# A change to a kernel

A Trainium2 kernel in Tile for eight cores. Each change is traced through the code before it is run; then its result is given, and at the end why.

## The inputs

From the reference program:

~~~python
D_MODEL = 1024
BATCH = 1
SEQ = 2048
DEPTH = 1
GRID_W = 64
CTX_LEN = 256
N_HEADS = 16
N_KV_HEADS = 4
HEAD_DIM = D_MODEL // N_HEADS
Q_GROUP = N_HEADS // N_KV_HEADS
WINDOW = 128
BLOCK = 128
ROPE_THETA = 10000.0
N_POOL_GROUPS = 4
POOL_WINDOWS = (2, 4, 8, 16)
POOL_WIDTH = D_MODEL // 2
POOL_GROUP_DIM = POOL_WIDTH // N_POOL_GROUPS
Q_WIDTH = N_HEADS * HEAD_DIM
KV_WIDTH = N_KV_HEADS * HEAD_DIM
N_BRANCHES = 2
GATE_WIDTH = N_BRANCHES * D_MODEL
IN_WIDTH = Q_WIDTH + 2 * KV_WIDTH + POOL_WIDTH + GATE_WIDTH
D_FF = 4 * D_MODEL
N_MOD = 6
ALPHA = (2.0 * DEPTH) ** 0.25
BETA = (8.0 * DEPTH) ** -0.25
LN_EPS = 1e-6
NEG_INF = -1e30
kernel_name = "hybrid_pool_swa_dit_block"
_first_inputs = setup_float32
_narrow_inputs = setup_float32
~~~

The reference program's inputs, by name, type and shape, before any split over the cores:

~~~text
x: bfloat16 [1, 2048, 1024]
c: bfloat16 [1, 1024]
ctx: bfloat16 [1, 256, 1024]
c_ctx: bfloat16 [1024]
w_ada: bfloat16 [1, 1024, 6144]
b_ada: bfloat16 [1, 6144]
w_in: bfloat16 [1, 1024, 4096]
w_attn_branch: bfloat16 [1, 1024, 1024]
w_pool: bfloat16 [1, 4, 128, 256]
pool_scale: bfloat16 [1, 1024]
attn_sink: bfloat16 [1, 16]
w_out: bfloat16 [1, 1024, 1024]
ln1_g: bfloat16 [1, 1024]
ln1_b: bfloat16 [1, 1024]
w_mlp_in: bfloat16 [1, 1024, 4096]
w_mlp_out: bfloat16 [1, 4096, 1024]
ln2_g: bfloat16 [1, 1024]
ln2_b: bfloat16 [1, 1024]
~~~

## The kernel

This version passes the check below.

~~~python
import math
import ml_dtypes
import numpy as np
import concourse.bass as bass
from concourse import mybir
F32 = mybir.dt.float32
BF = mybir.dt.bfloat16
ACT = mybir.ActivationFunctionType
OP = mybir.AluOpType
ET = mybir.EngineType
D = 1024
ALPHA = 2.0 ** 0.25
EPS = 1e-6
NC = 8
ROWS = 256
GROUPS = [list(range(NC))]
def input_shard_spec():
    return {}
def _tables():
    bf = ml_dtypes.bfloat16
    d = np.arange(128) % 64
    half, dd = d // 32, d % 32
    inv = 1.0 / (10000.0 ** ((dd % 16) / 16.0))
    sign = np.where(dd < 16, -1.0, 1.0)
    cs = np.zeros((NC, 128, 2, 512), np.float64)
    for p in range(NC):
        pos = np.clip(np.arange(512) + p * ROWS - 128, 0, 2047)
        coord = np.where(half[:, None] == 0, (pos // 64)[None], (pos % 64)[None])
        ang = coord * inv[:, None]
        cs[p, :, 0] = np.cos(ang)
        cs[p, :, 1] = np.sin(ang) * sign[:, None]
    sq = np.zeros((128, 2, 128))
    sq[:, 0] = np.eye(128)
    partner = np.where(dd < 16, np.arange(128) + 16, np.arange(128) - 16)
    sq[partner, 1, np.arange(128)] = 1.0
    j, i = np.arange(128)[:, None], np.arange(128)[None]
    mk = np.zeros((NC, 128, 2, 2, 128))
    mk[:, :, :, 0] = (j >= i)[None, :, None]
    mk[:, :, :, 1] = (j <= i)[None, :, None]
    mk[0, :, 0, 0] = 0.0
    mk[NC - 1, :, 1, 1] = 0.0
    ic = np.zeros((NC, 4, ROWS))
    t = np.arange(2048)
    for g, w in enumerate((2, 4, 8, 16)):
        cnt = np.clip(t + w // 2, 0, 2048) - np.clip(t - w // 2, 0, 2048)
        ic[:, g] = (1.0 / cnt).reshape(NC, ROWS)
    fl = np.ones((NC, 2))
    fl[0, 0] = 0.0
    fl[NC - 1, 1] = 0.0
    sel = np.zeros((8, 8, 128))
    for r in range(8):
        sel[r, r] = 1.0
    return dict(
        cs=cs.astype(bf), sq=sq.astype(bf), mk=mk.astype(bf), ic=ic.astype(bf),
        fl=fl.astype(np.float32), sel=sel.astype(bf), id16=np.eye(16, dtype=np.float32),
    )
def kernel(tc, ins, outs):
    nc = tc.nc
    out = outs[0]
    T = {k: nc.inline_tensor(v, name="tbl_" + k) for k, v in _tables().items()}
    pid = nc.sync.partition_id()
    x, ctx = ins["x"], ins["ctx"]
    xt = x[0].rearrange("(n p) d -> n p d", p=128)
    w_ada, w_in = ins["w_ada"][0], ins["w_in"][0]
    w_ab, w_pool, w_out = ins["w_attn_branch"][0], ins["w_pool"][0], ins["w_out"][0]
    w1, w2 = ins["w_mlp_in"][0], ins["w_mlp_out"][0]
    from contextlib import ExitStack
    es = ExitStack()
    with es:
        const = es.enter_context(tc.sbuf_pool(name="const", bufs=1))
        ring = es.enter_context(tc.sbuf_pool(name="ring", bufs=10))
        small = es.enter_context(tc.sbuf_pool(name="small", bufs=4))
        mid = es.enter_context(tc.sbuf_pool(name="mid", bufs=1))
        psum = es.enter_context(tc.psum_pool(name="psum", bufs=4))
        psz = es.enter_context(tc.psum_pool(name="psz", bufs=2))
        def acc(name="acc"):
            return psum.tile([128, 512], F32, name=name, tag="acc")
        cT = const.tile([128, 8, 2], BF, name="cT")
        nc.scalar.dma_start(out=cT[:, :, 0], in_=ins["c"][0].rearrange("(p j) -> p j", j=8))
        nc.scalar.dma_start(out=cT[:, :, 1], in_=ins["c_ctx"].rearrange("(p j) -> p j", j=8))
        wa_v = w_ada.rearrange("(p j) n -> p j n", j=8)
        wa1 = ring.tile([128, 8, 512], BF, name="wa1", tag="ring")
        nc.sync.dma_start(out=wa1[:, :, 0:256], in_=wa_v[:, :, bass.ds(pid * 256, 256)])
        bada1 = const.tile([2, 256], BF, name="bada1")
        b_ada = ins["b_ada"]
        nc.sync.dma_start(out=bada1[:], in_=b_ada[0:1, bass.ds(pid * 256, 256)].to_broadcast([2, 256]))
        sq = const.tile([128, 2, 128], BF, name="sq")
        nc.scalar.dma_start(out=sq[:], in_=T["sq"][:])
        ident = sq[:, 0, :]
        id16 = const.tile([16, 16], F32, name="id16")
        nc.scalar.dma_start(out=id16[:], in_=T["id16"][:])
        x_own = const.tile([128, 2, D], BF, name="x_own")
        nc.sync.dma_start(out=x_own[:], in_=x[0, bass.ds(pid * ROWS, ROWS), :].rearrange("(n p) d -> p n d", p=128))
        early_cm = tc.sbuf_pool(name="early", bufs=1)
        early = early_cm.__enter__()
        xh = early.tile([128, 2, D], BF, name="xh")
        cx = early.tile([128, 2, D], BF, name="cx")
        nc.scalar.dma_start(out=cx[:], in_=ctx[0].rearrange("(n p) d -> p n d", p=128))
        first = tc.manual_schedule(engines={ET.PE, ET.DVE, ET.Activation})
        first.__enter__()
        wz = const.tile([128, 512], BF, name="wz")
        nc.vector.memset(wz[:], 0.0)
        mhalf = const.tile([128, 1], F32, name="mhalf")
        nc.vector.memset(mhalf[:], -0.5)
        def warm(n):
            for _ in range(n):
                w_ = acc("warm")
                nc.tensor.matmul(w_[:], wz[:, 0:128], wz[:], start=True, stop=True)
        th = small.tile([128, 16], F32, name="th", bufs=1)
        nc.scalar.activation(th[:], cT[:].rearrange("p j c -> p (j c)"), ACT.Tanh, scale=0.5)
        sc = const.tile([128, 8, 2], BF, name="sc")
        thx = small.tile([128, 16], F32, name="thx", bufs=1)
        nc.vector.scalar_tensor_tensor(thx[:], th[:], 1.0, cT[:].rearrange("p j c -> p (j c)"), OP.add, OP.mult)
        nc.vector.tensor_scalar(sc[:].rearrange("p j c -> p (j c)"), thx[:], 0.5, None, OP.mult)
        m1 = const.tile([2, 256], F32, name="m1")
        warm(12)
        pm = acc("pm1")
        for j in range(8):
            nc.tensor.matmul(pm[0:2, 0:256], sc[:, j, :], wa1[:, j, 0:256], start=(j == 0), stop=(j == 7))
        m1_add = nc.vector.tensor_tensor(m1[:], pm[0:2, 0:256], bada1[:], OP.add)
        g1all = const.tile([16, 256], F32, name="g1all")
        with tc.collective(replica_groups=GROUPS, shared_outs=[g1all[:]], sems=1) as cc:
            inc = cc.remote_dma_broadcast_einops(g1all[:], m1[:], remote_sem=cc.sems[0], repeat="R p f -> S (R p) f")
            cc.wait_inc(cc.sems[0], inc, acquire=[g1all[:]])
        first_load = []
        def load(dst, src):
            d = nc.sync.dma_start(out=dst, in_=src)
            if not first_load:
                tc.add_manual_dep(d.ins, m1_add.ins.name, mybir.DependencyInfo(mybir.DependencyClass.Sync, mybir.DependencyReason.DATA), reason="after the exchange's source")
                first_load.append(d)
            else:
                tc.add_manual_dep(d.ins, first_load[0].ins.name, mybir.DependencyInfo(mybir.DependencyClass.NoSync, mybir.DependencyReason.DATA), reason="queue order")
            return d
        def load_ring(src, name):
            t = ring.tile([128, 8, 512], BF, name=name, tag="ring")
            load(t[:], src)
            return t
        def win(cols):
            return w_in.rearrange("(k p) n -> p k n", p=128)[:, :, cols]
        def load_g(i):
            return load_ring(win(slice(2048 + i * 512, 2560 + i * 512)), f"w_g{i}")
        def regroup(i, raw_q):
            t_ = ring.tile([128, 8, 512], BF, name=f"w_q{i}", tag="ring")
            for k in range(8):
                nc.vector.tensor_copy(t_[:, k, :].rearrange("p (j hh d) -> p hh j d", j=4, hh=2), raw_q[:, k, :].rearrange("p (hh j d) -> p hh j d", hh=2, j=4))
            return t_
        w_kv = load_ring(win(slice(1024, 1536)), "w_kv")
        w_g = [load_g(0)]
        load(xh[:, 0, :], xt[bass.ds((pid * 2 + 15) % 16, 1)][0])
        load(xh[:, 1, :], xt[bass.ds((pid * 2 + 2) % 16, 1)][0])
        cs = const.tile([128, 2, 512], BF, name="cs")
        load(cs[:], T["cs"][bass.ds(pid, 1)])
        w_qr = [load_ring(win(slice(0, 512)), "w_qr0")]
        w_g.append(load_g(1))
        w_qr.append(load_ring(win(slice(512, 1024)), "w_qr1"))
        mk = const.tile([128, 2, 2, 128], BF, name="mk")
        load(mk[:], T["mk"][bass.ds(pid, 1)])
        sink = const.tile([128, 16], F32, name="sink")
        sinkb = const.tile([128, 16], BF, name="sinkb")
        load(sinkb[:], ins["attn_sink"][0:1, :].to_broadcast([128, 16]))
        def ln_stats(src, eps=EPS):
            st = small.tile([128, 2, 6], F32, name="st")
            for h in range(2):
                nc.vector.bn_stats(st[:, h, :], src[:, h * 512:h * 512 + 512])
            mv = small.tile([128, 2], F32, name="mv")
            nc.vector.bn_aggr(mv[:], st[:].rearrange("p a b -> p (a b)"))
            rs = small.tile([128, 1], F32, name="rs")
            ve = small.tile([128, 1], F32, name="ve")
            nc.vector.tensor_scalar(ve[:], mv[:, 1:2], eps, None, OP.add)
            nc.gpsimd.tensor_tensor(rs[:], ve[:], mhalf[:], OP.pow)
            return mv, rs
        uT = early.tile([128, 8, 512], BF, name="uT")
        ucT = early.tile([128, 8, 256], BF, name="ucT")
        def norms(srcs):
            xns = []
            stats = [ln_stats(src) for src in srcs]
            for src, (mv, rs) in zip(srcs, stats):
                xn = early.tile([128, D], BF, name="xn", bufs=2)
                nc.vector.tensor_scalar(xn[:], src, mv[:, 0:1], rs[:], OP.subtract, OP.mult)
                xns.append(xn)
            return xns
        def transposes(xns):
            tp = psz.tile([128, 8, 256], BF, name="tp", tag="z")
            for i, xn in enumerate(xns):
                for k in range(8):
                    nc.tensor.transpose(tp[:, k, i * 128:i * 128 + 128], xn[:, k * 128:k * 128 + 128], ident)
            return tp
        def modulate(tp, dst, c):
            for k in range(8):
                s_, b_ = modc[:, c, 1, k:k + 1], modc[:, c, 0, k:k + 1]
                if k % 2:
                    nc.scalar.activation(dst(k), tp(k), ACT.Identity, bias=b_, scale=s_)
                else:
                    nc.vector.tensor_scalar(dst(k), tp(k), s_, b_, OP.mult, OP.add)
        xn_o = norms([x_own[:, i, :] for i in range(2)])
        tp_o = transposes(xn_o)
        warm(4)
        pt = acc("pt1")
        for j in range(2):
            nc.tensor.matmul(pt[:, j * 16:j * 16 + 16], g1all[:, j * 128:j * 128 + 128], id16[:], start=True, stop=True)
        modc = const.tile([128, 2, 2, 8], F32, name="modc")
        pv1 = pt[:, 0:32].rearrange("p (j s r c) -> p c s r j", j=2, s=2, r=4, c=2)
        for c in range(2):
            nc.vector.tensor_copy(modc[:, c, 0, :].rearrange("p (r j) -> p r j", j=2), pv1[:, c, 0])
            nc.vector.tensor_scalar(modc[:, c, 1, :].rearrange("p (r j) -> p r j", j=2), pv1[:, c, 1], 1.0, None, OP.add)
        modulate(lambda k: tp_o[:, k, :], lambda k: uT[:, k, 128:384], 0)
        kT = mid.tile([128, 2, 512], BF, name="kT")
        kcT = mid.tile([128, 2, 256], BF, name="kcT")
        vt = mid.tile([128, 6, 4, 66], BF, name="vt", tag="hT0")
        nc.vector.memset(vt[:, :, :, 64:65], 1.0)
        qT = mid.tile([128, 2, 2, 4, 128], BF, name="qT")
        tg = mid.tile([128, 16, ROWS], BF, name="tg", tag="hT1")
        def proj2(lhs, rhs, name):
            ps = acc(name)
            for c in range(2):
                for k in range(8):
                    nc.tensor.matmul(ps[:, c * 256:c * 256 + 256], lhs(c, k), rhs(k), start=(k == 0), stop=(k == 7))
            return ps
        def v_proj(lhs, i):
            ps = acc("pv")
            for k in range(8):
                nc.tensor.matmul(ps[:, 0:256], lhs(k), w_kv[:, k, 256:512], start=(k == 0), stop=(k == 7))
            nc.scalar.activation(vt[:, i, :, 0:64], ps[:, 0:256].rearrange("p (h d) -> p h d", h=4), ACT.Copy)
        def rope_raw(ps):
            raw = mid.tile([128, 512], BF, name="raw", bufs=3)
            nc.scalar.activation(raw[:], ps[:], ACT.Copy)
            return raw
        def rope_perm(raw):
            pp = acc("prm")
            nc.tensor.matmul(pp[:], sq[:, 1, :], raw[:], start=True, stop=True)
            return pp
        def rope_mix(raw, pp, cos, sin, split, dst, src4):
            t2 = mid.tile([128, 512], BF, name="t2", bufs=2)
            nc.vector.tensor_tensor(split(raw[:]), split(raw[:]), cos, OP.mult)
            nc.vector.tensor_tensor(split(t2[:]), split(pp[:]), sin, OP.mult)
            nc.vector.tensor_tensor(dst, src4(raw[:]), src4(t2[:]), OP.add)
        wk = lambda c, k: w_kv[:, k, c * 128:c * 128 + 128]
        csv = cs[:].rearrange("p a (s t) -> p a s t", s=4)
        def gate_pair(i):
            ps = acc("pg")
            for c2 in range(2):
                c = i * 2 + c2
                for k in range(8):
                    nc.tensor.matmul(ps[:, c2 * 256:c2 * 256 + 256], w_g[c // 4][:, k, (c % 4) * 128:(c % 4) * 128 + 128], uT[:, k, 128:384], start=(k == 0), stop=(k == 7))
            nc.scalar.activation(tg[:, i * 2:i * 2 + 2, :].rearrange("p c t -> p (c t)"), ps[:], ACT.Tanh, scale=0.5)
        two = "p (c t) -> p c t"
        ps = proj2(wk, lambda k: uT[:, k, 128:384], "pk")
        raw_ko = rope_raw(ps)
        for i in (1, 2):
            v_proj(lambda k, i=i: uT[:, k, i * 128:i * 128 + 128], i)
        xn_c = norms([cx[:, i, :] for i in range(2)])
        gate_pair(0)
        pp_ko = rope_perm(raw_ko)
        tp_c = transposes(xn_c)
        modulate(lambda k: tp_c[:, k, :], lambda k: ucT[:, k, :], 1)
        gate_pair(1)
        bc = lambda a: a.unsqueeze(1).to_broadcast([128, 2, 256])
        rope_mix(raw_ko, pp_ko, bc(cs[:, 0, 128:384]), bc(cs[:, 1, 128:384]), lambda v: v.rearrange(two, c=2), kT[:, :, 128:384], lambda v: v.rearrange(two, c=2))
        xn_h = norms([xh[:, i, :] for i in range(2)])
        ps = proj2(wk, lambda k: ucT[:, k, :], "pkc")
        nc.scalar.activation(kcT[:].rearrange("p c t -> p (c t)"), ps[:], ACT.Copy)
        for i in range(2):
            v_proj(lambda k, i=i: ucT[:, k, i * 128:i * 128 + 128], 4 + i)
        uhT = lambda k: uT[:, k, :].rearrange("p (s t) -> p s t", s=4)[:, 0::3, :]
        tp_h = transposes(xn_h)
        modulate(lambda k: tp_h[:, k, :].rearrange("p (s t) -> p s t", s=2), uhT, 0)
        w_q = [regroup(0, w_qr[0])]
        csq = cs[:, :, 128:384].unsqueeze(2).to_broadcast([128, 2, 2, 256])
        def q_proj(kp, jj):
            ps = proj2(lambda c, k: w_q[kp][:, k, (jj * 2 + c) * 128:(jj * 2 + c) * 128 + 128], lambda k: uT[:, k, 128:384], "pq")
            return rope_raw(ps)
        def q_fin(kp, jj, raw, pp):
            rope_mix(raw, pp, csq[:, 0], csq[:, 1], lambda v: v.rearrange("p (j t) -> p j t", j=2), qT[:, kp, :, jj * 2:jj * 2 + 2, :], lambda v: v.rearrange("p (j t q) -> p t j q", j=2, t=2))
        w_q_raw = []
        raw0 = q_proj(0, 0)
        raw1 = q_proj(0, 1)
        pp0 = rope_perm(raw0)
        ps = proj2(wk, uhT, "pkh")
        raw_kh = rope_raw(ps)
        q_fin(0, 0, raw0, pp0)
        pp1 = rope_perm(raw1)
        for i in (0, 3):
            v_proj(lambda k, i=i: uT[:, k, i * 128:i * 128 + 128], i)
        q_fin(0, 1, raw1, pp1)
        pp_kh = rope_perm(raw_kh)
        w_q.append(regroup(1, w_qr[1]))
        gate_pair(2)
        kv5 = "p (c s t) -> p c s t"
        bh = lambda a: a.unsqueeze(1).to_broadcast([128, 2, 2, 128])
        f5 = lambda v: v.rearrange(kv5, c=2, s=2)
        kdst = kT[:].rearrange("p c (s t) -> p c s t", s=4)[:, :, 0::3, :]
        t2h = mid.tile([128, 512], BF, name="t2", bufs=2)
        for c in range(2):
            cc_ = slice(c * 256, c * 256 + 256)
            hv = lambda v: v[:, cc_].rearrange("p (s t) -> p s t", s=2)
            nc.vector.tensor_tensor(hv(raw_kh), hv(raw_kh), csv[:, 0, 0::3, :], OP.mult)
            nc.vector.tensor_tensor(hv(t2h), hv(pp_kh), csv[:, 1, 0::3, :], OP.mult)
            nc.vector.tensor_tensor(kdst[:, c], hv(raw_kh), hv(t2h), OP.add)
        nc.vector.tensor_scalar(sink[:], sinkb[:], 80.0, None, OP.min)
        nc.scalar.activation(sink[:], sink[:], ACT.Exp)
        gate_pair(3)
        raw0 = q_proj(1, 0)
        raw1 = q_proj(1, 1)
        pp0 = rope_perm(raw0)
        q_fin(1, 0, raw0, pp0)
        first.__exit__(None, None, None)
        second = tc.manual_schedule(engines={ET.PE})
        second.__enter__()
        w_p = load_ring(win(slice(1536, 2048)), "w_p")
        wa2 = load_ring(wa_v[:, :, bass.ds(pid * 512 + 2048, 512)], "wa2")
        bada2 = const.tile([1, 512], BF, name="bada2")
        load(bada2[:], b_ada[0:1, bass.ds(pid * 512 + 2048, 512)])
        fl = const.tile([128, 2], F32, name="fl")
        load(fl[:], T["fl"][bass.ds(pid, 1)].to_broadcast([128, 2]))
        ic = const.tile([128, 4, ROWS], BF, name="ic")
        load(ic[:].rearrange("p g t -> p (g t)"), T["ic"][bass.ds(pid, 1)].rearrange("o g t -> o (g t)").to_broadcast([128, 4 * ROWS]))
        w_g.append(load_g(2))
        w_g.append(load_g(3))
        sel = const.tile([8, 8, 128], BF, name="sel")
        load(sel[:], T["sel"][:])
        w_pl = const.tile([128, 4, 256], BF, name="w_pl")
        load(w_pl[:], w_pool.rearrange("g c d -> c g d"))
        ps_col = const.tile([128, 8], BF, name="ps_col")
        load(ps_col[:], ins["pool_scale"][0].rearrange("(k p) -> p k", p=128))
        w_abt = [load_ring(w_ab.rearrange("(k p) n -> p k n", p=128)[:, :, i * 512:i * 512 + 512], f"w_ab{i}") for i in range(2)]
        w_ot = [load_ring(w_out.rearrange("(k p) n -> p k n", p=128)[:, :, i * 512:i * 512 + 512], f"w_o{i}") for i in range(2)]
        lnb = {}
        for nm in ("ln1_g", "ln1_b", "ln2_g", "ln2_b"):
            lnb[nm] = const.tile([128, D], BF, name=nm)
            load(lnb[nm][:], ins[nm][0:1, :].to_broadcast([128, D]))
        attnT = mid.tile([128, 8, ROWS], BF, name="attnT")
        ao = mid.tile([128, 2, 16, 64], BF, name="ao")
        den = mid.tile([128, 2, 16], F32, name="den")
        rec = mid.tile([128, 2, 16], F32, name="rec")
        NE = 272
        pe = mid.tile([128, 4, NE], BF, name="pe")
        s2 = mid.tile([128, 4, NE], BF, name="s2")
        s4 = mid.tile([128, 3, NE], BF, name="s4")
        pooled = mid.tile([128, 4, ROWS], BF, name="pooled")
        psf = const.tile([128, 8], F32, name="psf")
        m2 = const.tile([1, 512], F32, name="m2")
        g2all = const.tile([8, 512], F32, name="g2all")
        mod2 = const.tile([128, 2, 8], F32, name="mod2")
        g2bf = const.tile([8, 512], BF, name="g2bf")
        gb = const.tile([128, 2, D], BF, name="gb")
        def p_proj(g):
            ps = acc("pp")
            for k in range(8):
                nc.tensor.matmul(ps[:, 0:NE], w_p[:, k, g * 128:g * 128 + 128], uT[:, k, 120:120 + NE], start=(k == 0), stop=(k == 7))
            nc.vector.tensor_copy(pe[:, g, :], ps[:, 0:NE])
        def pooling():
            nc.vector.tensor_scalar(pe[:, :, 0:8], pe[:, :, 0:8], fl[:, 0:1], None, OP.mult)
            nc.vector.tensor_scalar(pe[:, :, 264:272], pe[:, :, 264:272], fl[:, 1:2], None, OP.mult)
            nc.vector.tensor_tensor(s2[:, :, 0:271], pe[:, :, 0:271], pe[:, :, 1:272], OP.add)
            nc.vector.tensor_tensor(pooled[:, 0, :], s2[:, 0, 7:263], ic[:, 0, :], OP.mult)
            nc.vector.tensor_tensor(s4[:, :, 0:269], s2[:, 1:4, 0:269], s2[:, 1:4, 2:271], OP.add)
            nc.vector.tensor_tensor(pooled[:, 1, :], s4[:, 0, 6:262], ic[:, 1, :], OP.mult)
            nc.vector.tensor_tensor(s2[:, 2:4, 0:265], s4[:, 1:3, 0:265], s4[:, 1:3, 4:269], OP.add)
            nc.vector.tensor_tensor(pooled[:, 2, :], s2[:, 2, 4:260], ic[:, 2, :], OP.mult)
            nc.vector.tensor_tensor(s4[:, 2, 0:257], s2[:, 3, 0:257], s2[:, 3, 8:265], OP.add)
            nc.vector.tensor_tensor(pooled[:, 3, :], s4[:, 2, 0:256], ic[:, 3, :], OP.mult)
            nc.vector.tensor_tensor(pooled[:], pooled[:], pe[:, :, 8:264], OP.subtract)
        def mod2_send():
            pm = acc("pm2")
            for j in range(8):
                nc.tensor.matmul(pm[0:1, :], sc[:, j, 0:1], wa2[:, j, :], start=(j == 0), stop=(j == 7))
            nc.vector.tensor_tensor(m2[:], pm[0:1, :], bada2[:], OP.add)
            with tc.collective(replica_groups=GROUPS, shared_outs=[g2all[:]], sems=1) as cc:
                inc = cc.remote_dma_broadcast_einops(g2all[:], m2[:], remote_sem=cc.sems[0], repeat="R p f -> S (R p) f")
                cc.wait_inc(cc.sems[0], inc, acquire=[g2all[:]])
        def mod2_use():
            pt = acc("pt2")
            for j in range(4):
                nc.tensor.matmul(pt[:, j * 8:j * 8 + 8], g2all[:, j * 128:j * 128 + 128], id16[0:8, 0:8], start=True, stop=True)
            pv2 = pt[:, 0:32].rearrange("p (j s r) -> p s r j", j=4, s=4, r=2)
            nc.vector.tensor_copy(mod2[:, 0, :].rearrange("p (r j) -> p r j", j=4), pv2[:, 1])
            nc.vector.tensor_scalar(mod2[:, 1, :].rearrange("p (r j) -> p r j", j=4), pv2[:, 2], 1.0, None, OP.add)
            nc.vector.tensor_copy(g2bf[:], g2all[:])
            for gi, (r0, f) in enumerate(((0, 0.5 / ALPHA), (6, 1.0 / ALPHA))):
                for h in range(2):
                    pb = acc("pb")
                    nc.tensor.matmul(pb[:], sel[:, r0 + h, :], g2bf[:], start=True, stop=True)
                    nc.vector.tensor_scalar(gb[:, gi, h * 512:h * 512 + 512], pb[:], f, None, OP.mult)
            for i in range(2):
                for k in range(8):
                    nc.vector.tensor_tensor(w_ot[i][:, k, :], w_ot[i][:, k, :], gb[:, 0, i * 512:i * 512 + 512], OP.mult)
        def pool_gate(c):
            nc.vector.tensor_scalar(tg[:, 8 + c, :], tg[:, 8 + c, :], 1.0, psf[:, c:c + 1], OP.add, OP.mult)
        def pool_out(c2):
            pl = acc("ppl")
            for c1 in range(2):
                c = c2 * 2 + c1
                nc.tensor.matmul(pl[:, c1 * 256:c1 * 256 + 256], w_pl[:, c // 2, (c % 2) * 128:(c % 2) * 128 + 128], pooled[:, c // 2, :], start=True, stop=True)
            d_ = tg[:, 8 + c2 * 2:10 + c2 * 2, :].rearrange("p c t -> p (c t)")
            nc.vector.tensor_tensor(d_, pl[:], d_, OP.mult)
        def psf_cast():
            nc.vector.tensor_copy(psf[:], ps_col[:])
        def scores(t, kp, kt):
            sps = psz.tile([128, 2, 512], F32, name="sps", tag="z")
            for b in range(2):
                sl = slice(b * 64, b * 64 + 64)
                if kt < 3:
                    kk = kT[sl, kp, (t + kt) * 128:(t + kt) * 128 + 128]
                else:
                    kk = kcT[sl, kp, (kt - 3) * 128:(kt - 3) * 128 + 128]
                nc.tensor.matmul(sps[:, b, :], kk, qT[sl, kp, t].rearrange("p j q -> p (j q)"), start=True, stop=True)
            pt_ = mid.tile([128, 2, 512], BF, name="pt_", bufs=8)
            nc.scalar.activation(pt_[:], sps[:], ACT.Exp, scale=0.125)
            if kt in (0, 2):
                mv_ = pt_[:].rearrange("p b (j q) -> p (b j) q", j=4)
                mb = mk[:, t, kt // 2, :].unsqueeze(1).to_broadcast([128, 8, 128])
                nc.vector.tensor_tensor(mv_, mv_, mb, OP.mult)
            return pt_
        def weighted(t, kp, b, pts):
            kv = kp * 2 + b
            pa = acc("pa")
            for j in range(4):
                for n, kt in enumerate(KTS):
                    vi = t + kt if kt < 3 else kt + 1
                    nc.tensor.matmul(pa[:, j * 65:j * 65 + 65], pts[kt][:, b, j * 128:j * 128 + 128], vt[:, vi, kv, 0:65], start=(n == 0), stop=(n == 4))
            pav = pa[:, 0:260].rearrange("p (j e) -> p j e", j=4)
            hs = slice(kv * 4, kv * 4 + 4)
            nc.vector.tensor_tensor(den[:, t, hs], pav[:, :, 64], sink[:, hs], OP.add)
            nc.vector.reciprocal(rec[:, t, hs], den[:, t, hs])
            nc.vector.tensor_tensor(ao[:, t, hs, :], pav[:, :, 0:64], rec[:, t, hs].unsqueeze(2).to_broadcast([128, 4, 64]), OP.mult)
        KTS = (0, 2, 1, 3, 4)
        from functools import partial
        fill = [lambda: q_fin(1, 1, raw1, rope_perm(raw1)), partial(p_proj, 0), partial(p_proj, 1), partial(p_proj, 2), partial(p_proj, 3), pooling, mod2_send, partial(gate_pair, 4), psf_cast, partial(gate_pair, 5), partial(gate_pair, 6), partial(gate_pair, 7), mod2_use]
        fill += [partial(pool_gate, c) for c in range(8)]
        fill += [partial(pool_out, c) for c in range(4)]
        pe_fill = [f for f in fill]
        def next_fill(n=1):
            for _ in range(n):
                if pe_fill:
                    pe_fill.pop(0)()
        prev = None
        for t in range(2):
            for kp in range(2):
                pts = {}
                for n, kt in enumerate(KTS):
                    pts[kt] = scores(t, kp, kt)
                    if n == 1 and prev is not None:
                        weighted(*prev[:2], 0, prev[2])
                    elif n == 2 and prev is not None:
                        weighted(*prev[:2], 1, prev[2])
                    else:
                        next_fill()
                prev = (t, kp, pts)
        next_fill(2)
        for b in range(2):
            weighted(*prev[:2], b, prev[2])
        next_fill(100)
        early_cm.__exit__(None, None, None)
        late = es.enter_context(tc.sbuf_pool(name="late", bufs=1, reuse_waits="tile"))
        mT = mid.tile([128, 8, ROWS], BF, name="mT")
        x1 = late.tile([128, 2, D], BF, name="x1")
        u2T = late.tile([128, 8, ROWS], BF, name="u2T")
        tps = {}
        def attn_t(t):
            tpa = acc_bf("tpa")
            for k in range(8):
                nc.tensor.transpose(tpa[:, k, :], ao[:, t, 2 * k:2 * k + 2, :].rearrange("p h d -> p (h d)"), ident)
            nc.scalar.activation(attnT[:, :, t * 128:t * 128 + 128], tpa[:], ACT.Copy)
        def merge(t, f):
            tcol = slice(t * 128, t * 128 + 128)
            pa = acc("pad")
            for c4 in range(4):
                for k in range(8):
                    nc.tensor.matmul(pa[:, c4 * 128:c4 * 128 + 128], w_abt[f][:, k, c4 * 128:c4 * 128 + 128], attnT[:, k, tcol], start=(k == 0), stop=(k == 7))
            ma = mid.tile([128, 4, 128], BF, name="ma", bufs=2)
            nc.vector.scalar_tensor_tensor(ma[:], tg[:, f * 4:f * 4 + 4, tcol], 1.0, pa[:].rearrange("p (c t) -> p c t", c=4), OP.add, OP.mult)
            nc.vector.tensor_tensor(mT[:, f * 4:f * 4 + 4, tcol], ma[:], tg[:, 8 + f * 4:12 + f * 4, tcol], OP.add)
        def out_proj(t):
            tcol = slice(t * 128, t * 128 + 128)
            z = psz.tile([128, 2, 512], F32, name="z1", tag="z")
            for n in range(2):
                nc.tensor.matmul(z[:, n, :], ident, x_own[:, t, n * 512:n * 512 + 512], start=True, stop=False)
                for k in range(8):
                    nc.tensor.matmul(z[:, n, :], mT[:, k, tcol], w_ot[n][:, k, :], start=False, stop=(k == 7))
            mv, rs = ln_stats(z[:].rearrange("p a b -> p (a b)"), eps=EPS / ALPHA ** 2)
            nm_ = small.tile([128, 1], F32, name="nmr")
            nc.vector.scalar_tensor_tensor(nm_[:], mv[:, 0:1], -1.0, rs[:], OP.mult, OP.mult)
            xn1 = late.tile([128, D], BF, name="xn1", bufs=2)
            nc.scalar.activation(xn1[:], z[:].rearrange("p a b -> p (a b)"), ACT.Identity, bias=nm_[:], scale=rs[:])
            nc.vector.tensor_tensor(xn1[:], xn1[:], lnb["ln1_g"][:], OP.mult)
            nc.vector.tensor_tensor(x1[:, t, :], xn1[:], lnb["ln1_b"][:], OP.add)
            mv, rs = ln_stats(x1[:, t, :])
            xn2 = late.tile([128, D], BF, name="xn2", bufs=2)
            nc.vector.tensor_scalar(xn2[:], x1[:, t, :], mv[:, 0:1], rs[:], OP.subtract, OP.mult)
            return xn2
        def acc_bf(name):
            return psum.tile([128, 8, 128], BF, name=name, tag="acc")
        def to_u2(t, xn2):
            tcol = slice(t * 128, t * 128 + 128)
            tp = acc_bf("tp2")
            for k in range(8):
                nc.tensor.transpose(tp[:, k, :], xn2[:, k * 128:k * 128 + 128], ident)
            for k in range(8):
                if k % 2:
                    nc.scalar.activation(u2T[:, k, tcol], tp[:, k, :], ACT.Identity, bias=mod2[:, 0, k:k + 1], scale=mod2[:, 1, k:k + 1])
                else:
                    nc.vector.tensor_scalar(u2T[:, k, tcol], tp[:, k, :], mod2[:, 1, k:k + 1], mod2[:, 0, k:k + 1], OP.mult, OP.add)
        attn_t(0)
        attn_t(1)
        merge(0, 0)
        merge(0, 1)
        merge(1, 0)
        xn2_0 = out_proj(0)
        merge(1, 1)
        xn2_1 = out_proj(1)
        w1t = [load_ring(w1.rearrange("(k p) n -> p k n", p=128)[:, :, i * 512:i * 512 + 512], f"w1_{i}") for i in range(8)]
        hTs = [mid.tile([128, 32, 128], BF, name=f"hT{t}", tag=f"hT{t}") for t in range(2)]
        w2v = w2.rearrange("(s k p) n -> s p k n", s=8, p=128)
        w2t = []
        for i in range(8):
            t_ = ring.tile([128, 4, 1024], BF, name=f"w2_{i}", tag="ring")
            load(t_[:], w2v[i])
            w2t.append(t_)
        def scale_w2(i):
            for k in range(4):
                nc.vector.tensor_tensor(w2t[i][:, k, :], w2t[i][:, k, :], gb[:, 1, :], OP.mult)
        def mlp_in(i, t):
            tcol = slice(t * 128, t * 128 + 128)
            ph = acc("ph")
            for c4 in range(4):
                for k in range(8):
                    nc.tensor.matmul(ph[:, c4 * 128:c4 * 128 + 128], w1t[i][:, k, c4 * 128:c4 * 128 + 128], u2T[:, k, tcol], start=(k == 0), stop=(k == 7))
            rl = late.tile([128, 512], BF, name="rl", bufs=3)
            nc.scalar.activation(rl[:], ph[:], ACT.Relu)
            v = rl[:].rearrange("p (c t) -> p c t", c=4)
            nc.vector.tensor_tensor(hTs[t][:, i * 4:i * 4 + 4, :], v, v, OP.mult)
        to_u2(0, xn2_0)
        for i in range(3):
            mlp_in(i, 0)
        to_u2(1, xn2_1)
        mlp_in(3, 0)
        for i in range(4):
            mlp_in(i, 1)
        for i in range(4, 8):
            mlp_in(i, 0)
            mlp_in(i, 1)
        for i in range(8):
            scale_w2(i)
        for t in range(2):
            z = psz.tile([128, 2, 512], F32, name="z2", tag="z")
            for n in range(2):
                nc.tensor.matmul(z[:, n, :], ident, x1[:, t, n * 512:n * 512 + 512], start=True, stop=False)
            for kf in range(32):
                for n in range(2):
                    nc.tensor.matmul(z[:, n, :], hTs[t][:, kf, :], w2t[kf // 4][:, kf % 4, n * 512:n * 512 + 512], start=False, stop=(kf == 31))
            mv, rs = ln_stats(z[:].rearrange("p a b -> p (a b)"), eps=EPS / ALPHA ** 2)
            nm_ = small.tile([128, 1], F32, name="nmr2")
            nc.vector.scalar_tensor_tensor(nm_[:], mv[:, 0:1], -1.0, rs[:], OP.mult, OP.mult)
            for h in range(2):
                hc = slice(h * 512, h * 512 + 512)
                on = late.tile([128, 512], BF, name="on", bufs=2)
                og = late.tile([128, 512], BF, name="og", bufs=4)
                nc.scalar.activation(on[:], z[:, h, :], ACT.Identity, bias=nm_[:], scale=rs[:])
                nc.vector.tensor_tensor(on[:], on[:], lnb["ln2_g"][:, hc], OP.mult)
                nc.vector.tensor_tensor(og[:], on[:], lnb["ln2_b"][:, hc], OP.add)
                ga = ring.tile([128, 8, 512], BF, name=f"ga{t}{h}", tag="ring")
                with tc.collective(replica_groups=GROUPS, shared_outs=[ga[:]], sems=1) as cc:
                    inc = cc.remote_dma_broadcast_einops(ga[:], og[:], remote_sem=cc.sems[0], repeat="R p f -> S p R f")
                    cc.wait_inc(cc.sems[0], inc, acquire=[ga[:]])
                ov = out[0].rearrange("(r t p) d -> t p r d", r=8, t=2)
                nc.sync.dma_start(out=ov[t, :, :, hc], in_=ga[:])
        second.__exit__(None, None, None)
~~~

## The check

Each version is built for the chip and then run in the instruction-level simulator with its race detector on. The run must end, and the outputs must be finite and agree with the reference within bounds. A version can fail by a data race, a semaphore race, a deadlock, NaN or inf, wrong values, a read of memory that it has not written, or a refusal by the build. The simulator fills memory that was never written with NaN and refuses most reads of bytes that still belong to an earlier tile. Tile gives a tile its slot at its first write; tiles of one tag take their slots in the order in which the code first writes them, while other ready work may be reordered; a deadlock over slots is found when the kernel is built.

## Change 1, to the kernel above

~~~diff
--- before.py
+++ after.py
@@ -3,6 +3,7 @@
 import numpy as np
 import concourse.bass as bass
 from concourse import mybir
+from concourse.libnrt import PhysicalAddress, get_dma_mask_from_physical, logical_to_physical_core_id
 F32 = mybir.dt.float32
 BF = mybir.dt.bfloat16
 ACT = mybir.ActivationFunctionType
@@ -79,6 +80,8 @@
         nc.scalar.dma_start(out=cT[:, :, 0], in_=ins["c"][0].rearrange("(p j) -> p j", j=8))
         nc.scalar.dma_start(out=cT[:, :, 1], in_=ins["c_ctx"].rearrange("(p j) -> p j", j=8))
         wa_v = w_ada.rearrange("(p j) n -> p j n", j=8)
+        x_own = const.tile([128, 2, D], BF, name="x_own")
+        nc.sync.dma_start(out=x_own[:], in_=x[0, bass.ds(pid * ROWS, ROWS), :].rearrange("(n p) d -> p n d", p=128))
         wa1 = ring.tile([128, 8, 512], BF, name="wa1", tag="ring")
         nc.sync.dma_start(out=wa1[:, :, 0:256], in_=wa_v[:, :, bass.ds(pid * 256, 256)])
         bada1 = const.tile([2, 256], BF, name="bada1")
@@ -89,23 +92,22 @@
         ident = sq[:, 0, :]
         id16 = const.tile([16, 16], F32, name="id16")
         nc.scalar.dma_start(out=id16[:], in_=T["id16"][:])
-        x_own = const.tile([128, 2, D], BF, name="x_own")
-        nc.sync.dma_start(out=x_own[:], in_=x[0, bass.ds(pid * ROWS, ROWS), :].rearrange("(n p) d -> p n d", p=128))
         early_cm = tc.sbuf_pool(name="early", bufs=1)
         early = early_cm.__enter__()
         xh = early.tile([128, 2, D], BF, name="xh")
         cx = early.tile([128, 2, D], BF, name="cx")
-        nc.scalar.dma_start(out=cx[:], in_=ctx[0].rearrange("(n p) d -> p n d", p=128))
+        w_kv = ring.tile([128, 8, 512], BF, name="w_kv", tag="ring")
+        nc.sync.dma_start(out=w_kv[:], in_=w_in.rearrange("(k p) n -> p k n", p=128)[:, :, 1024:1536])
         first = tc.manual_schedule(engines={ET.PE, ET.DVE, ET.Activation})
         first.__enter__()
-        wz = const.tile([128, 512], BF, name="wz")
+        wz = const.tile([128, 256], BF, name="wz")
         nc.vector.memset(wz[:], 0.0)
         mhalf = const.tile([128, 1], F32, name="mhalf")
         nc.vector.memset(mhalf[:], -0.5)
         def warm(n):
             for _ in range(n):
                 w_ = acc("warm")
-                nc.tensor.matmul(w_[:], wz[:, 0:128], wz[:], start=True, stop=True)
+                nc.tensor.matmul(w_[:, 0:256], wz[:, 0:128], wz[:], start=True, stop=True)
         th = small.tile([128, 16], F32, name="th", bufs=1)
         nc.scalar.activation(th[:], cT[:].rearrange("p j c -> p (j c)"), ACT.Tanh, scale=0.5)
         sc = const.tile([128, 8, 2], BF, name="sc")
@@ -113,15 +115,65 @@
         nc.vector.scalar_tensor_tensor(thx[:], th[:], 1.0, cT[:].rearrange("p j c -> p (j c)"), OP.add, OP.mult)
         nc.vector.tensor_scalar(sc[:].rearrange("p j c -> p (j c)"), thx[:], 0.5, None, OP.mult)
         m1 = const.tile([2, 256], F32, name="m1")
-        warm(12)
-        pm = acc("pm1")
-        for j in range(8):
-            nc.tensor.matmul(pm[0:2, 0:256], sc[:, j, :], wa1[:, j, 0:256], start=(j == 0), stop=(j == 7))
-        m1_add = nc.vector.tensor_tensor(m1[:], pm[0:2, 0:256], bada1[:], OP.add)
         g1all = const.tile([16, 256], F32, name="g1all")
-        with tc.collective(replica_groups=GROUPS, shared_outs=[g1all[:]], sems=1) as cc:
-            inc = cc.remote_dma_broadcast_einops(g1all[:], m1[:], remote_sem=cc.sems[0], repeat="R p f -> S (R p) f")
-            cc.wait_inc(cc.sems[0], inc, acquire=[g1all[:]])
+        def mod1_send():
+            pm = acc("pm1")
+            for j in range(8):
+                nc.tensor.matmul(pm[0:2, 0:256], sc[:, j, :], wa1[:, j, 0:256], start=(j == 0), stop=(j == 7))
+            add = nc.vector.tensor_tensor(m1[:], pm[0:2, 0:256], bada1[:], OP.add)
+            with tc.collective(replica_groups=GROUPS, shared_outs=[g1all[:]], sems=1) as cc:
+                inc = cc.remote_dma_broadcast_einops(g1all[:], m1[:], remote_sem=cc.sems[0], repeat="R p f -> S (R p) f")
+                cc.wait_inc(cc.sems[0], inc, acquire=[g1all[:]])
+            return add
+        def ln_stats(src, eps=EPS, on_act=False):
+            mv = small.tile([128, 2], F32, name="mv")
+            ve = small.tile([128, 1], F32, name="ve")
+            if on_act:
+                jk = ucT[:, 0:4, :].rearrange("p k t -> p (k t)")
+                sm = small.tile([128, 2], F32, name="sm", bufs=1)
+                m_2 = small.tile([128, 1], F32, name="m_2", bufs=1)
+                nc.scalar.activation(jk, src, ACT.Copy, accum_out=sm[:, 0:1])
+                nc.scalar.activation(jk, src, ACT.Square, scale=1.0 / 32.0, accum_out=sm[:, 1:2])
+                nc.vector.tensor_scalar(mv[:, 0:1], sm[:, 0:1], 1.0 / D, None, OP.mult)
+                nc.vector.tensor_tensor(m_2[:], mv[:, 0:1], mv[:, 0:1], OP.mult)
+                nc.vector.scalar_tensor_tensor(ve[:], sm[:, 1:2], eps, m_2[:], OP.add, OP.subtract)
+            else:
+                st = small.tile([128, 2, 6], F32, name="st")
+                for h in range(2):
+                    nc.vector.bn_stats(st[:, h, :], src[:, h * 512:h * 512 + 512])
+                nc.vector.bn_aggr(mv[:], st[:].rearrange("p a b -> p (a b)"))
+                nc.vector.tensor_scalar(ve[:], mv[:, 1:2], eps, None, OP.add)
+            rs = small.tile([128, 1], F32, name="rs")
+            nc.gpsimd.tensor_tensor(rs[:], ve[:], mhalf[:], OP.pow)
+            return mv, rs
+        uT = early.tile([128, 8, 512], BF, name="uT")
+        ucT = early.tile([128, 8, 256], BF, name="ucT")
+        def normalize(src, st):
+            xn = early.tile([128, D], BF, name="xn", bufs=2)
+            nc.vector.tensor_scalar(xn[:], src, st[0][:, 0:1], st[1][:], OP.subtract, OP.mult)
+            return xn
+        def norms(srcs):
+            stats = [ln_stats(src) for src in srcs]
+            return [normalize(src, st) for src, st in zip(srcs, stats)]
+        def transposes(xns):
+            tp = psz.tile([128, 8, 256], BF, name="tp", tag="z")
+            for i, xn in enumerate(xns):
+                for k in range(8):
+                    nc.tensor.transpose(tp[:, k, i * 128:i * 128 + 128], xn[:, k * 128:k * 128 + 128], ident)
+            return tp
+        def modulate(tp, dst, c):
+            for k in range(8):
+                s_, b_ = modc[:, c, 1, k:k + 1], modc[:, c, 0, k:k + 1]
+                if k in (1, 4, 7):
+                    nc.scalar.activation(dst(k), tp(k), ACT.Identity, bias=b_, scale=s_)
+                else:
+                    nc.vector.tensor_scalar(dst(k), tp(k), s_, b_, OP.mult, OP.add)
+        warm(32)
+        st0 = ln_stats(x_own[:, 0, :])
+        st1 = ln_stats(x_own[:, 1, :], on_act=True)
+        xn_o = [normalize(x_own[:, 0, :], st0)]
+        m1_add = mod1_send()
+        xn_o.append(normalize(x_own[:, 1, :], st1))
         first_load = []
         def load(dst, src):
             d = nc.sync.dma_start(out=dst, in_=src)
@@ -144,13 +196,13 @@
             for k in range(8):
                 nc.vector.tensor_copy(t_[:, k, :].rearrange("p (j hh d) -> p hh j d", j=4, hh=2), raw_q[:, k, :].rearrange("p (hh j d) -> p hh j d", hh=2, j=4))
             return t_
-        w_kv = load_ring(win(slice(1024, 1536)), "w_kv")
+        load(cx[:], ctx[0].rearrange("(n p) d -> p n d", p=128))
         w_g = [load_g(0)]
+        w_qr = [load_ring(win(slice(0, 512)), "w_qr0")]
         load(xh[:, 0, :], xt[bass.ds((pid * 2 + 15) % 16, 1)][0])
         load(xh[:, 1, :], xt[bass.ds((pid * 2 + 2) % 16, 1)][0])
         cs = const.tile([128, 2, 512], BF, name="cs")
         load(cs[:], T["cs"][bass.ds(pid, 1)])
-        w_qr = [load_ring(win(slice(0, 512)), "w_qr0")]
         w_g.append(load_g(1))
         w_qr.append(load_ring(win(slice(512, 1024)), "w_qr1"))
         mk = const.tile([128, 2, 2, 128], BF, name="mk")
@@ -158,43 +210,8 @@
         sink = const.tile([128, 16], F32, name="sink")
         sinkb = const.tile([128, 16], BF, name="sinkb")
         load(sinkb[:], ins["attn_sink"][0:1, :].to_broadcast([128, 16]))
-        def ln_stats(src, eps=EPS):
-            st = small.tile([128, 2, 6], F32, name="st")
-            for h in range(2):
-                nc.vector.bn_stats(st[:, h, :], src[:, h * 512:h * 512 + 512])
-            mv = small.tile([128, 2], F32, name="mv")
-            nc.vector.bn_aggr(mv[:], st[:].rearrange("p a b -> p (a b)"))
-            rs = small.tile([128, 1], F32, name="rs")
-            ve = small.tile([128, 1], F32, name="ve")
-            nc.vector.tensor_scalar(ve[:], mv[:, 1:2], eps, None, OP.add)
-            nc.gpsimd.tensor_tensor(rs[:], ve[:], mhalf[:], OP.pow)
-            return mv, rs
-        uT = early.tile([128, 8, 512], BF, name="uT")
-        ucT = early.tile([128, 8, 256], BF, name="ucT")
-        def norms(srcs):
-            xns = []
-            stats = [ln_stats(src) for src in srcs]
-            for src, (mv, rs) in zip(srcs, stats):
-                xn = early.tile([128, D], BF, name="xn", bufs=2)
-                nc.vector.tensor_scalar(xn[:], src, mv[:, 0:1], rs[:], OP.subtract, OP.mult)
-                xns.append(xn)
-            return xns
-        def transposes(xns):
-            tp = psz.tile([128, 8, 256], BF, name="tp", tag="z")
-            for i, xn in enumerate(xns):
-                for k in range(8):
-                    nc.tensor.transpose(tp[:, k, i * 128:i * 128 + 128], xn[:, k * 128:k * 128 + 128], ident)
-            return tp
-        def modulate(tp, dst, c):
-            for k in range(8):
-                s_, b_ = modc[:, c, 1, k:k + 1], modc[:, c, 0, k:k + 1]
-                if k % 2:
-                    nc.scalar.activation(dst(k), tp(k), ACT.Identity, bias=b_, scale=s_)
-                else:
-                    nc.vector.tensor_scalar(dst(k), tp(k), s_, b_, OP.mult, OP.add)
-        xn_o = norms([x_own[:, i, :] for i in range(2)])
         tp_o = transposes(xn_o)
-        warm(4)
+        warm(3)
         pt = acc("pt1")
         for j in range(2):
             nc.tensor.matmul(pt[:, j * 16:j * 16 + 16], g1all[:, j * 128:j * 128 + 128], id16[:], start=True, stop=True)
@@ -246,48 +263,43 @@
         two = "p (c t) -> p c t"
         ps = proj2(wk, lambda k: uT[:, k, 128:384], "pk")
         raw_ko = rope_raw(ps)
+        xn_c = norms([cx[:, i, :] for i in range(2)])
         for i in (1, 2):
             v_proj(lambda k, i=i: uT[:, k, i * 128:i * 128 + 128], i)
-        xn_c = norms([cx[:, i, :] for i in range(2)])
         gate_pair(0)
-        pp_ko = rope_perm(raw_ko)
         tp_c = transposes(xn_c)
         modulate(lambda k: tp_c[:, k, :], lambda k: ucT[:, k, :], 1)
+        pp_ko = rope_perm(raw_ko)
         gate_pair(1)
+        w_q = [regroup(0, w_qr[0])]
+        ps = proj2(wk, lambda k: ucT[:, k, :], "pkc")
+        nc.scalar.activation(kcT[:].rearrange("p c t -> p (c t)"), ps[:], ACT.Copy)
+        xn_h = norms([xh[:, i, :] for i in range(2)])
+        for i in range(2):
+            v_proj(lambda k, i=i: ucT[:, k, i * 128:i * 128 + 128], 4 + i)
         bc = lambda a: a.unsqueeze(1).to_broadcast([128, 2, 256])
         rope_mix(raw_ko, pp_ko, bc(cs[:, 0, 128:384]), bc(cs[:, 1, 128:384]), lambda v: v.rearrange(two, c=2), kT[:, :, 128:384], lambda v: v.rearrange(two, c=2))
-        xn_h = norms([xh[:, i, :] for i in range(2)])
-        ps = proj2(wk, lambda k: ucT[:, k, :], "pkc")
-        nc.scalar.activation(kcT[:].rearrange("p c t -> p (c t)"), ps[:], ACT.Copy)
-        for i in range(2):
-            v_proj(lambda k, i=i: ucT[:, k, i * 128:i * 128 + 128], 4 + i)
         uhT = lambda k: uT[:, k, :].rearrange("p (s t) -> p s t", s=4)[:, 0::3, :]
-        tp_h = transposes(xn_h)
-        modulate(lambda k: tp_h[:, k, :].rearrange("p (s t) -> p s t", s=2), uhT, 0)
-        w_q = [regroup(0, w_qr[0])]
         csq = cs[:, :, 128:384].unsqueeze(2).to_broadcast([128, 2, 2, 256])
         def q_proj(kp, jj):
             ps = proj2(lambda c, k: w_q[kp][:, k, (jj * 2 + c) * 128:(jj * 2 + c) * 128 + 128], lambda k: uT[:, k, 128:384], "pq")
             return rope_raw(ps)
         def q_fin(kp, jj, raw, pp):
             rope_mix(raw, pp, csq[:, 0], csq[:, 1], lambda v: v.rearrange("p (j t) -> p j t", j=2), qT[:, kp, :, jj * 2:jj * 2 + 2, :], lambda v: v.rearrange("p (j t q) -> p t j q", j=2, t=2))
-        w_q_raw = []
         raw0 = q_proj(0, 0)
+        tp_h = transposes(xn_h)
+        modulate(lambda k: tp_h[:, k, :].rearrange("p (s t) -> p s t", s=2), uhT, 0)
         raw1 = q_proj(0, 1)
         pp0 = rope_perm(raw0)
+        q_fin(0, 0, raw0, pp0)
         ps = proj2(wk, uhT, "pkh")
         raw_kh = rope_raw(ps)
-        q_fin(0, 0, raw0, pp0)
         pp1 = rope_perm(raw1)
+        q_fin(0, 1, raw1, pp1)
+        w_q.append(regroup(1, w_qr[1]))
         for i in (0, 3):
             v_proj(lambda k, i=i: uT[:, k, i * 128:i * 128 + 128], i)
-        q_fin(0, 1, raw1, pp1)
         pp_kh = rope_perm(raw_kh)
-        w_q.append(regroup(1, w_qr[1]))
-        gate_pair(2)
-        kv5 = "p (c s t) -> p c s t"
-        bh = lambda a: a.unsqueeze(1).to_broadcast([128, 2, 2, 128])
-        f5 = lambda v: v.rearrange(kv5, c=2, s=2)
         kdst = kT[:].rearrange("p c (s t) -> p c s t", s=4)[:, :, 0::3, :]
         t2h = mid.tile([128, 512], BF, name="t2", bufs=2)
         for c in range(2):
@@ -296,9 +308,9 @@
             nc.vector.tensor_tensor(hv(raw_kh), hv(raw_kh), csv[:, 0, 0::3, :], OP.mult)
             nc.vector.tensor_tensor(hv(t2h), hv(pp_kh), csv[:, 1, 0::3, :], OP.mult)
             nc.vector.tensor_tensor(kdst[:, c], hv(raw_kh), hv(t2h), OP.add)
+        gate_pair(2)
         nc.vector.tensor_scalar(sink[:], sinkb[:], 80.0, None, OP.min)
         nc.scalar.activation(sink[:], sink[:], ACT.Exp)
-        gate_pair(3)
         raw0 = q_proj(1, 0)
         raw1 = q_proj(1, 1)
         pp0 = rope_perm(raw0)
@@ -425,10 +437,18 @@
             nc.vector.tensor_tensor(ao[:, t, hs, :], pav[:, :, 0:64], rec[:, t, hs].unsqueeze(2).to_broadcast([128, 4, 64]), OP.mult)
         KTS = (0, 2, 1, 3, 4)
         from functools import partial
-        fill = [lambda: q_fin(1, 1, raw1, rope_perm(raw1)), partial(p_proj, 0), partial(p_proj, 1), partial(p_proj, 2), partial(p_proj, 3), pooling, mod2_send, partial(gate_pair, 4), psf_cast, partial(gate_pair, 5), partial(gate_pair, 6), partial(gate_pair, 7), mod2_use]
-        fill += [partial(pool_gate, c) for c in range(8)]
-        fill += [partial(pool_out, c) for c in range(4)]
-        pe_fill = [f for f in fill]
+        def p_last():
+            p_proj(3)
+            pooling()
+        def pool_gates():
+            psf_cast()
+            for c in range(8):
+                pool_gate(c)
+        def gates_mod2():
+            mod2_use()
+            gate_pair(7)
+        pe_fill = [lambda: q_fin(1, 1, raw1, rope_perm(raw1)), mod2_send, partial(p_proj, 0), partial(p_proj, 1), partial(p_proj, 2), p_last, partial(gate_pair, 3), partial(gate_pair, 4), partial(gate_pair, 5), mod2_use, partial(gate_pair, 6), partial(gate_pair, 7), pool_gates]
+        pe_fill += [partial(pool_out, c) for c in range(4)]
         def next_fill(n=1):
             for _ in range(n):
                 if pe_fill:
@@ -501,11 +521,11 @@
                 else:
                     nc.vector.tensor_scalar(u2T[:, k, tcol], tp[:, k, :], mod2[:, 1, k:k + 1], mod2[:, 0, k:k + 1], OP.mult, OP.add)
         attn_t(0)
-        attn_t(1)
         merge(0, 0)
         merge(0, 1)
+        attn_t(1)
+        xn2_0 = out_proj(0)
         merge(1, 0)
-        xn2_0 = out_proj(0)
         merge(1, 1)
         xn2_1 = out_proj(1)
         w1t = [load_ring(w1.rearrange("(k p) n -> p k n", p=128)[:, :, i * 512:i * 512 + 512], f"w1_{i}") for i in range(8)]
@@ -541,27 +561,53 @@
             mlp_in(i, 1)
         for i in range(8):
             scale_w2(i)
+        def to_rank0(pieces):
+            with tc.collective(replica_groups=GROUPS, shared_outs=[ga[:] for ga, _ in pieces], sems=1) as cc:
+                for arm in tc.SwitchCoreId([ET.Pool]):
+                    r = arm.logical % NC
+                    base = arm.logical - r
+                    phys = [logical_to_physical_core_id(base + i, arm.node_id_4) for i in range(NC)]
+                    masks = [get_dma_mask_from_physical(p, phys[0]) for p in phys]
+                    dst = PhysicalAddress.from_phys(phys[0])
+                    for ga, og in pieces:
+                        cc.remote_dma(ga[:, r, :], og[:], remote_sem=cc.sems[0], pid=dst.pnc, routing_id=arm.pa.rid, dma_engine_mask=masks[r])
+                    if r == 0:
+                        cc.wait_inc(cc.sems[0], len(pieces) * sum(m.bit_count() for m in masks), acquire=[ga[:] for ga, _ in pieces])
+        ov = out[0].rearrange("(r t p) d -> t p r d", r=8, t=2)
         for t in range(2):
             z = psz.tile([128, 2, 512], F32, name="z2", tag="z")
+            st = small.tile([128, 2, 6], F32, name="st2")
             for n in range(2):
                 nc.tensor.matmul(z[:, n, :], ident, x1[:, t, n * 512:n * 512 + 512], start=True, stop=False)
-            for kf in range(32):
-                for n in range(2):
+                for kf in range(32):
                     nc.tensor.matmul(z[:, n, :], hTs[t][:, kf, :], w2t[kf // 4][:, kf % 4, n * 512:n * 512 + 512], start=False, stop=(kf == 31))
-            mv, rs = ln_stats(z[:].rearrange("p a b -> p (a b)"), eps=EPS / ALPHA ** 2)
+                nc.vector.bn_stats(st[:, n, :], z[:, n, :])
+            mv = small.tile([128, 2], F32, name="mv2")
+            nc.vector.bn_aggr(mv[:], st[:].rearrange("p a b -> p (a b)"))
+            ve = small.tile([128, 1], F32, name="ve2")
+            rs = small.tile([128, 1], F32, name="rs2")
+            nc.vector.tensor_scalar(ve[:], mv[:, 1:2], EPS / ALPHA ** 2, None, OP.add)
+            nc.gpsimd.tensor_tensor(rs[:], ve[:], mhalf[:], OP.pow)
             nm_ = small.tile([128, 1], F32, name="nmr2")
             nc.vector.scalar_tensor_tensor(nm_[:], mv[:, 0:1], -1.0, rs[:], OP.mult, OP.mult)
+            pieces = []
             for h in range(2):
                 hc = slice(h * 512, h * 512 + 512)
                 on = late.tile([128, 512], BF, name="on", bufs=2)
                 og = late.tile([128, 512], BF, name="og", bufs=4)
-                nc.scalar.activation(on[:], z[:, h, :], ACT.Identity, bias=nm_[:], scale=rs[:])
+                if h:
+                    nc.vector.tensor_scalar(on[:], z[:, h, :], mv[:, 0:1], rs[:], OP.subtract, OP.mult)
+                else:
+                    nc.scalar.activation(on[:], z[:, h, :], ACT.Identity, bias=nm_[:], scale=rs[:])
                 nc.vector.tensor_tensor(on[:], on[:], lnb["ln2_g"][:, hc], OP.mult)
                 nc.vector.tensor_tensor(og[:], on[:], lnb["ln2_b"][:, hc], OP.add)
                 ga = ring.tile([128, 8, 512], BF, name=f"ga{t}{h}", tag="ring")
-                with tc.collective(replica_groups=GROUPS, shared_outs=[ga[:]], sems=1) as cc:
-                    inc = cc.remote_dma_broadcast_einops(ga[:], og[:], remote_sem=cc.sems[0], repeat="R p f -> S p R f")
-                    cc.wait_inc(cc.sems[0], inc, acquire=[ga[:]])
-                ov = out[0].rearrange("(r t p) d -> t p r d", r=8, t=2)
-                nc.sync.dma_start(out=ov[t, :, :, hc], in_=ga[:])
+                pieces.append((ga, og))
+                if t == 1:
+                    to_rank0(pieces[h:])
+            if t == 0:
+                to_rank0(pieces)
+            for h in range(2):
+                eng = nc.scalar if (t, h) == (1, 1) else nc.sync
+                eng.dma_start(out=ov[t, :, :, h * 512:h * 512 + 512], in_=pieces[h][0][:])
         second.__exit__(None, None, None)
~~~

### Trace

1. The hunks in order.
   - A `libnrt` import.
   - `x_own` is loaded before `wa1`; `w_kv` goes to sync before the exchange; `cx` moves behind `m1_add`.
   - `wz` shrinks to 256 columns.
   - `mod1_send` wraps the first exchange. `ln_stats` gains `on_act`, using `ucT` as scratch and new tags `sm`, `m_2`. `modulate` puts k = 1, 4, 7 on ScalarE.
   - Loads, norms, K/Q/V projections and regroups are reordered.
   - `gate_pair(3)` moves into the fill list, and the gate, pooling and modulation work moves within it.
   - `attn_t(1)` and `out_proj(0)` trade places with merges.
   - The tail gets `to_rank0`, tags `st2`, `mv2`, `ve2`, `rs2`, column-half matmul order, and a last store from scalar.

2. Space, per partition, assuming tiles round up to 32 bytes.
   - const: 35872 after the cut of `wz` to 512.
   - ring: 10 x 8192 = 81920.
   - mid: 67680, with `vt` and `tg` inside the 8192-byte `hT` slots.
   - late: 4 x 4096 + 3072 + 2048 + 4096 = 25600, larger than early's 24576.
   - small: `st` 256, five [128,1]/[128,2] tags of 128, `th` and `thx` 64 each, so 1024. New: `st2` 256, three of 128, `sm` and `m_2` 32 each, so 704.
   - Sum: 212800. The Trainium skill puts usable SBUF at about 208 KiB, 212992. It fits narrowly; the `wz` cut of 512 is what makes room.

3. Does `on_act` read something unwritten? `jk` is `ucT[:, 0:4, :]`, 1024 contiguous bf16, allocated before the call. It is only written, twice, by ScalarE; the later `modulate` into `ucT` is a tracked write after write. `sm[:, 0:1]` and `sm[:, 1:2]` receive the fp32 sums. Scale 1/32 squared gives x²/1024, and `1.0 / D` gives the mean, so `ve` = E[x²] + eps − mean². `mv[:, 1:2]` stays unwritten on this path, and `normalize` reads only `st[0][:, 0:1]`. Closed. Later calls take the default path, so none touches `ucT` after early closes.

4. First exchange: `m1` is written by `add`, then broadcast; `g1all` is read by `pt1` after the `acquire`. `load` still names `m1_add.ins`. `w_kv` is loaded directly into ring slot 1, and `wk`, `v_proj` use that same name. `cx` is loaded before `xn_c` reads it. No missing producer.

5. Ring slots. First writes: wa1, w_kv, w_g0, w_qr0, w_g1, w_qr1, w_q0, w_q1, w_p, wa2 fill ten. Then w_g2 takes wa1, and w_g3, w_ab0, w_ab1, w_o0 and w_o1 need five more slots to come free. Can `gate_pair(3)`, now delayed, lock w_o0? It needs only w_g1 and `uT`, and is the seventh fill; `mod2_use`, which scales `w_ot`, is the tenth. No cycle. Middle: w1_0..w1_7 take slots of earlier weight tiles, all of whose readers precede `mlp_in`. Last: w2_0..w2_7 take w_o0, w_o1, w1_0..w1_5; ga00 and ga01 take w1_6, w1_7; ga10 and ga11 take w2_0, w2_1, last read by the t = 1 matmuls.

6. `raw`, three slots: raw_ko 0, raw0 1, raw1 2, raw_kh 0. `rope_mix` of raw_ko precedes raw0, so slot 0 is free for raw_kh. The second raw0 takes slot 1 after `q_fin(0, 0)`, and raw1 slot 2 after `q_fin(0, 1)`. `xn`, two slots: xn_c follows the xn_o transposes, xn_h follows those of xn_c. The ordering advances.

7. Do four `acc` banks lock while `pp_ko` stays live? After it come pg1, pkc and two pv. The second pv may need pp_ko's bank, released by the DVE mix. DVE before that mix runs `regroup(0)` and the xn_h norms, which need loads and tp_c's transposes, both earlier than that pv. It closes without a cycle.

8. Fill count: 5 in the first (t, kp), 3 in each of three more, then 2, giving 16; `next_fill(100)` takes the last of 17. `raw1` in the first lambda is the `q_proj(1, 1)` result. `pool_gates` comes after `gate_pair(7)` and before every `pool_out`; `p_last` pools after the fourth projection. `gates_mod2` is unused. `out_proj(0)` reads only t = 0 columns of `mT`, written by `merge(0, 0)` and `merge(0, 1)`.

9. Tail PSUM: `bn_stats` reads bank n = 0 of z while TensorE fills n = 1. The skill lets different banks be accessed together. VectorE and ScalarE then normalise halves h = 1 and h = 0, again different banks. Each half's group starts on the identity matmul and stops at kf = 31.

10. `to_rank0`: each rank r sends `og` into `ga[:, r, :]` on rank 0. Rank 0 waits for pieces times the sum of mask bits: two pieces at t = 0, one for each t = 1 call, where `pieces[0:]` has one and `pieces[1:]` has one. Each collective has its own semaphore and each piece is sent once. Counts agree if one bit is one increment; the skill says each participating DMA engine increments, which supports this. Whether a sender waits for rank 0's slot is inside `tc.collective` with `shared_outs`; the printed lines do not show it.

11. On ranks 1 to 7 nothing writes `ga`, yet `eng.dma_start` reads it into those ranks' own `out`. Is that a refused read? It turns on whether `shared_outs` makes `ga` owner of the bytes there, and whether those ranks' outputs are compared; neither line is printed. Earlier contents of the slots are finite weights. The name `to_rank0` and the guarded wait fit an output taken from rank 0. This stays open as a risk.

12. Weighing: local dependencies, slots, banks and values close, and space closes narrowly. The riskiest access is the store from `ga` on ranks other than 0; on rank 0 it is closed by `acquire=[ga[:] for ga, _ in pieces]`. The forecast is a pass, with an unwritten or stale read as the main alternative.

Verdict before the run: it passes the check (chance of passing: 66 in 100).

### Result

The version read memory that it had not written, or went out of bounds.

~~~text
concourse.bass_interp.WorkerFailure: Worker process crashed during simulation: 7 (exit code 1)
Worker 7 raised RuntimeError: Attempt to read data for sbuf tensor ga00_2304 (id: 205) accessed memory that's potentially conflicting with
- w1_6_1557 (line 187, id: 170)
~~~

## Trying a fix

Step 11 found this fault: on worker 7 the store reads ga00_2304 (id 205), which no instruction there wrote, so the slot still belongs to w1_6_1557 (id 170, line 187). Every rank needs a local first write of each `ga`; one `memset` mends all four pieces.

~~~diff
--- before.py
+++ after.py
@@ -603,4 +603,5 @@
                 nc.vector.tensor_tensor(og[:], on[:], lnb["ln2_b"][:, hc], OP.add)
                 ga = ring.tile([128, 8, 512], BF, name=f"ga{t}{h}", tag="ring")
+                nc.vector.memset(ga[:], 0.0)
                 pieces.append((ga, og))
                 if t == 1:
~~~

The `memset` writes all bytes of `ga` on every rank before the collective that names it in `shared_outs`, so each store reads its own tile, and rank 0 still receives all eight parts over the zeros. No space, slot or count changes. The risks are that the outputs of ranks 1 to 7, now zeros, are compared too, and that the peers' writes are not ordered after rank 0's `memset`. A pass is likelier. Chance of passing: 72 in 100.

The patched version failed with a semaphore race.

~~~text
concourse.bass_interp.WorkerRaceCondition: Worker process crashed during simulation: 2 (exit code 1), 5 (exit code 1), 6 (exit code 1), 7 (exit code 1)
Worker 2 raised bass_rust.SemaphoreRace: core 4 (I-3491) increments semaphore 255:monotonic_255 from 50 to 52 and is ordered neither after Pool (I-2327)'s wait for it >= 48 nor after core 1 (I-2313) (incremented it to 34), core 4 (I-2313) (incremented it to 36), core 3 (I-2313) (incremented it to 38), core 6 (I-2313) (incremented it to 40), core 5 (I-2313) (incremented it to 42), core 7 (I-2313) (incremented it to 44), core 2 (I-2313) (incremented it to 46), core 0 (I-2313) (incremented it to 48), which that wait counted: on hardware it may land first and be what that wait saw instead.
(The other workers' errors are in this exception's `raised`, and on stderr.)
~~~

### A second try, on top of the first

The first fault is gone; one that it hid shows. Core 4's I-3491 raises semaphore 255 from 50 to 52, ordered neither after Pool's I-2327, waiting for 48, nor after the eight I-2313 increments from 32 to 48. Eight cores adding 2 make 16 a round, so 48 likely ends the third collective's round, `to_rank0(pieces)` at t = 0, and I-3491 likely belongs to the next. The broadcasts gave every core data from every peer; `cc.remote_dma(ga[:, r, :], ...)` gives it to rank 0 only, so nothing carries worker 2's wait to core 4 before another round. An all-core exchange between rounds, or no round after the one-way one, can repair this. One `to_rank0` call with all four pieces, following the `g2all` broadcast, supplies the latter.

~~~diff
--- before.py
+++ after.py
@@ -575,4 +575,5 @@
                         cc.wait_inc(cc.sems[0], len(pieces) * sum(m.bit_count() for m in masks), acquire=[ga[:] for ga, _ in pieces])
         ov = out[0].rearrange("(r t p) d -> t p r d", r=8, t=2)
+        pieces = []
         for t in range(2):
             z = psz.tile([128, 2, 512], F32, name="z2", tag="z")
@@ -591,5 +592,4 @@
             nm_ = small.tile([128, 1], F32, name="nmr2")
             nc.vector.scalar_tensor_tensor(nm_[:], mv[:, 0:1], -1.0, rs[:], OP.mult, OP.mult)
-            pieces = []
             for h in range(2):
                 hc = slice(h * 512, h * 512 + 512)
@@ -605,10 +605,8 @@
                 nc.vector.memset(ga[:], 0.0)
                 pieces.append((ga, og))
-                if t == 1:
-                    to_rank0(pieces[h:])
-            if t == 0:
-                to_rank0(pieces)
+        to_rank0(pieces)
+        for t in range(2):
             for h in range(2):
                 eng = nc.scalar if (t, h) == (1, 1) else nc.sync
-                eng.dma_start(out=ov[t, :, :, h * 512:h * 512 + 512], in_=pieces[h][0][:])
+                eng.dma_start(out=ov[t, :, :, h * 512:h * 512 + 512], in_=pieces[t * 2 + h][0][:])
         second.__exit__(None, None, None)
~~~

The single one-way collective is the last, so no later round can raise semaphore 255 under its wait, and the round before it is a full broadcast. Four `og` buffers and the four ring slots of `ga` hold all pieces, and `len(pieces)` scales the announced count. The risks left are that larger count, a comparison of the zeros stored by ranks 1 to 7, and an ordering that the end of the kernel needs. A pass is likelier. Chance of passing: 72 in 100.

The patched version passed the check.

The pass bears out that the race goes once no round follows the one-way one, and that zeros in the `out` of ranks 1 to 7 are accepted; it was not run on a chip. The patch removes both faults, but gives up the early t = 0 send and the split t = 1 sends. For the first fault the `memset` only gives the store bytes of its own tile: ranks 1 to 7 still store no result. "Every rank needs a local first write" is too wide: rank 0's `ga` is filled by sends, and a rank that skipped the store would read nothing. Which round I-3491 belongs to was guessed.

## Why change 1 failed

Two rules decide the case. The first comes from the check's text: most reads of bytes that still belong to an earlier tile are refused, this store's among them. `cc.wait_inc` only declares a count, and the join pads the other arms, so on ranks 1 to 7 the store is let through without data. The earlier kernel stored on every core too, but its `remote_dma_broadcast_einops` filled `ga` on every core.

The second concerns a wait for at least a count. A later increment is safe if it is ordered after the wait, or after the increments that the wait counted. Before the change, data from all peers likely supplied that order; the lines inside `tc.collective` are not printed.

On a chip, core 7 would likely store weight bytes in its `out` (not run). Whether that damages the result depends on whether `out` is per core, which is not printed.

The trace in hindsight. Step 11 reached the exact access, "On ranks 1 to 7 nothing writes `ga`, yet `eng.dma_start` reads it", and then left it open. It made the answer turn partly on whether those ranks' outputs are compared, and the refusal of a read does not depend on that. It also offered "Earlier contents of the slots are finite weights", which answers NaN but not the refusal of an earlier tile's bytes. Step 5 had already placed ga00 on w1_6's slot. Joining the two steps gives the failure on every rank but 0.

Step 12 rightly called that store the riskiest access, but then forecast a pass against its own finding.

Step 10 treated the wait as something rank 0 performs; it only declares a count. It also counted only the data increments: "Each collective has its own semaphore" leaves out semaphore 255, whose count runs on from one collective to the next. It left open how a sender waits for rank 0's slot, and did not ask what orders one one-way collective's round before the next. That second fault is absent from the patched version, where no round follows the single `to_rank0` call. The recounts of 212800 bytes and the 17 fills hold.

To carry over. When a broadcast becomes a send to one core, check that every later read of the destination on the other cores is guarded or has its own local write; finite old bytes do not make the read allowed. Then check what still orders each core's signals for the next collective after the other cores' waits, or after the increments that those waits counted, since the data may no longer do so.
